# A change to a kernel

A Trainium2 kernel in Tile. Each change is traced through the code before it is run; then its result is given, and at the end why.

## The inputs

From the reference program:

~~~python
D_MODEL = 1024
BATCH = 1
SEQ = 1024
DEPTH = 1
CTX_LEN = 256
GRID_W = 64
EPS = 1e-6
HG_HEADS = 4
HG_DK = 128
HG_DV = 128
HG_KEY_WIDTH = HG_HEADS * HG_DK
HG_WIDTH = HG_HEADS * HG_DV
HG_CHUNK = 16
CM_CHUNK = 128
CM_GROUPS = 4
CM_WIDTH = 512
CM_GROUP_DIM = CM_WIDTH // CM_GROUPS
ROWS_PER_CHUNK = CM_CHUNK // GRID_W
SPLIT_IDX = (HG_KEY_WIDTH, 2 * HG_KEY_WIDTH, 3 * HG_KEY_WIDTH, 3 * HG_KEY_WIDTH + HG_WIDTH,
             3 * HG_KEY_WIDTH + 2 * HG_WIDTH, 3 * HG_KEY_WIDTH + 2 * HG_WIDTH + 2 * CM_WIDTH)
D_IN = 3 * HG_KEY_WIDTH + 2 * HG_WIDTH + 2 * CM_WIDTH + 2 * D_MODEL
N_EXPERTS = 64
TOP_K = 8
N_EXPERT_GROUPS = 8
TOPK_GROUPS = 4
D_EXPERT = 256
D_SHARED = 256
ROUTED_SCALE = 2.5
MOE_BLOCK = 256
kernel_name = 'hybrid_hgrn2_chunkmlp_moe_prefix_dit'
_drawn_inputs = setup_inputs
def setup_inputs(seed: int = 0) -> dict:
    key = jax.random.key(seed)
    ks = jax.random.split(key, 26)
    def nrm(k, shape, scale):
        return jax.random.normal(k, shape, jnp.float32) * scale
    def gain(k, shape):
        return 1.0 + nrm(k, shape, 0.05)
    D = D_MODEL
    return {
        'x': nrm(ks[0], (BATCH, SEQ, D), 1.0),
        'c': nrm(ks[1], (BATCH, D), 1.0),
        'ctx': nrm(ks[2], (BATCH, CTX_LEN, D), 1.0),
        'c_ctx': nrm(ks[3], (D,), 1.0),
        'w_ada': nrm(ks[4], (DEPTH, D, 6 * D), 0.5 * D ** -0.5),
        'b_ada': nrm(ks[5], (DEPTH, 6 * D), 0.02),
        'g_pre_mix': gain(ks[6], (DEPTH, D)),
        'g_post_mix': gain(ks[7], (DEPTH, D)),
        'g_pre_ffn': gain(ks[8], (DEPTH, D)),
        'g_post_ffn': gain(ks[9], (DEPTH, D)),
        'w_in': nrm(ks[10], (DEPTH, D, D_IN), D ** -0.5),
        'lb_logits': nrm(ks[11], (2, DEPTH + 1, HG_KEY_WIDTH), 0.1),
        'g_hgrn_out': gain(ks[12], (DEPTH, HG_DV)),
        'cm_ln_g': gain(ks[13], (DEPTH, CM_WIDTH)),
        'cm_ln_b': nrm(ks[14], (DEPTH, CM_WIDTH), 0.02),
        'w_spatial': nrm(ks[15], (DEPTH, CM_GROUPS, CM_CHUNK, CM_CHUNK), CM_CHUNK ** -0.5),
        'b_spatial': 1.0 + nrm(ks[16], (DEPTH, CM_CHUNK, CM_GROUPS), 0.1),
        'w_branch_a': nrm(ks[17], (DEPTH, HG_WIDTH, D), HG_WIDTH ** -0.5),
        'w_branch_b': nrm(ks[18], (DEPTH, CM_WIDTH, D), CM_WIDTH ** -0.5),
        'w_out': nrm(ks[19], (DEPTH, D, D), D ** -0.5),
        'w_router': nrm(ks[20], (DEPTH, D, N_EXPERTS), D ** -0.5),
        'b_router': nrm(ks[21], (DEPTH, N_EXPERTS), 0.01),
        'w_expert_gu': nrm(ks[22], (DEPTH, N_EXPERTS, D, 2 * D_EXPERT), D ** -0.5),
        'w_expert_down': nrm(ks[23], (DEPTH, N_EXPERTS, D_EXPERT, D), D_EXPERT ** -0.5),
        'w_shared_gu': nrm(ks[24], (DEPTH, D, 2 * D_SHARED), D ** -0.5),
        'w_shared_down': nrm(ks[25], (DEPTH, D_SHARED, D), D_SHARED ** -0.5),
    }
def setup_inputs(seed=0):
    import zlib
    import numpy as np
    out = dict(_drawn_inputs(seed))
    spreads = {}
    factors = {'ctx': 8.0, 'c_ctx': 8.0, 'g_post_ffn': 3.779, 'lb_logits': 6.965, 'cm_ln_b': 4.69}
    for name, (base, spread) in spreads.items():
        noise = np.random.default_rng([zlib.crc32(name.encode()), seed]).standard_normal(out[name].shape)
        drawn = base * np.exp(spread * noise) if base else spread * noise
        out[name] = jnp.asarray(drawn.astype(out[name].dtype))
    for name, factor in factors.items():
        out[name] = (out[name] * factor).astype(out[name].dtype)
    return out
~~~

## The kernel

This version passes the check below. Parts that the changes do not touch are left out, as marked.

~~~python
from contextlib import ExitStack
import concourse.bass as bass
import concourse.tile as tile
from concourse import mybir
from concourse.bass import ds
from concourse.masks import make_identity
from concourse._compat import with_exitstack
F32 = mybir.dt.float32
F32R = mybir.dt.float32r
F16 = mybir.dt.float16
BF16 = mybir.dt.bfloat16
I32 = mybir.dt.int32
AF = mybir.ActivationFunctionType
OP = mybir.AluOpType
AX = mybir.AxisListType
PSUM = bass.MemoryType.PSUM
DRAM = bass.MemoryType.DRAM
P = 128
D = 1024
T = 1024
L = 256
NH = 4
KB = D // P
# ... lines 24 to 27 left out
C_Q, C_FF, C_FB, C_I, C_G, C_U, C_V, C_GA, C_GB = 0, 512, 1024, 1536, 2048, 2560, 3072, 3584, 4608
@with_exitstack
def layer(ctx: ExitStack, tc, x, c, cx, c_ctx, w_ada, b_ada, g_pre_mix, g_post_mix, g_pre_ffn, g_post_ffn, w_in,
          lb_logits, g_hgrn_out, cm_ln_g, cm_ln_b, w_spatial, b_spatial, w_branch_a, w_branch_b,
          w_out, w_router, b_router, w_expert_gu, w_expert_down, w_shared_gu, w_shared_down, out, dbg=None):
    nc = tc.nc
    V, A, G, TE, SP = nc.vector, nc.scalar, nc.gpsimd, nc.tensor, nc.sync
    x, cx = x[0], cx[0]
    w_ada, w_in, w_out = w_ada[0], w_in[0], w_out[0]
    wba, wbb = w_branch_a[0], w_branch_b[0]
    def dump(name, ap, idx=None):
        if dbg and name in dbg:
            d = dbg[name]
            SP.dma_start(d if idx is None else d[idx], ap)
    cp = ctx.enter_context(tc.tile_pool(name="const", bufs=1))
    ph1 = ExitStack()
    c1 = ph1.enter_context(tc.tile_pool(name="const1", bufs=1))
    ident = cp.tile([P, P], F32, name="ident")
    make_identity(nc, ident)
# ... lines 47 to 61 left out
    with tc.tile_pool(name="setup", bufs=1) as sp_:
# ... lines 63 to 71 left out
        V.tensor_scalar(c16i, colI, 4, None, op0=OP.arith_shift_right)
# ... lines 73 to 75 left out
        V.tensor_tensor(ge, ge, c16, op=OP.mult)
# ... lines 77 to 79 left out
        V.tensor_scalar(eye32, colF[:, 0:32], pF[:, 2:3], None, op0=OP.is_equal)
    vt = c1.tile([P, 64], F32, name="vt")
    scl = c1.tile([P, KB, 2], F32, name="scl")
    A1 = c1.tile([P, KB, 2], F32, name="A1")
    B1 = c1.tile([P, KB, 2], F32, name="B1")
    lbp = c1.tile([P, 8], F32, name="lbp")
    lbm = c1.tile([P, 8], F32, name="lbm")
    gout = c1.tile([P, 1], F32, name="gout")
    def rsqrt(pool, ss, n, mul, nm):
        v = pool.tile([P, n], F32, name=f"rv{nm}", tag="rv", bufs=3)
        i = pool.tile([P, n], I32, name=f"ri{nm}", tag="ri", bufs=3)
        y = pool.tile([P, n], F32, name=f"ry{nm}", tag="ry", bufs=4)
        t = pool.tile([P, n], F32, name=f"rt{nm}", tag="rt", bufs=3)
        V.tensor_scalar(v, ss, mul, EPS, op0=OP.mult, op1=OP.add)
        V.tensor_scalar(i, v.bitcast(I32), 1, None, op0=OP.arith_shift_right)
        V.tensor_scalar(y.bitcast(I32), i, -1.0, float(0x5F3759DF), op0=OP.mult, op1=OP.add)
        for _ in range(3):
            V.tensor_tensor(t, y, y, op=OP.mult)
            V.scalar_tensor_tensor(t, t, -0.5, v, op0=OP.mult, op1=OP.mult)
            V.scalar_tensor_tensor(y, t, 1.5, y, op0=OP.add, op1=OP.mult)
        return y
    def split(h, l, src, heng="act"):
        if heng == "act":
            A.copy(h, src)
        else:
            V.tensor_copy(h, src)
        V.tensor_sub(l, src, h.bitcast(F32))
    def mm3(ps, terms):
        n = len(terms)
        for i, (ah, al, bh, bl) in enumerate(terms):
            TE.matmul(ps, ah, bh, start=(i == 0), stop=False)
            TE.matmul(ps, ah, bl, start=False, stop=False)
# ... lines 112 to 136 stand in the diff
    sg_ = t2("sg_", (P, 16))
    A.activation(sg_, vt[:, 0:16], AF.Sigmoid)
    V.tensor_tensor(scl.rearrange("p k s -> p s k"), vt[:, 0:16].rearrange("p (s k) -> p s k", s=2),
                    sg_.rearrange("p (s k) -> p s k", s=2), op=OP.mult)
    lbv = vt[:, 40:56].rearrange("p (a b k) -> p a b k", a=2, b=2)
    lm = t2("lm", (P, 8))
    lmv = lm.rearrange("p (a k) -> p a k", a=2)
    V.tensor_tensor(lmv, lbv[:, :, 0, :], lbv[:, :, 1, :], op=OP.max)
    le = t2("le", (P, 2, 8))
    for b in range(2):
        V.tensor_tensor(le[:, b].rearrange("p (a k) -> p a k", a=2), lbv[:, :, b, :], lmv, op=OP.subtract)
    A.activation(le, le, AF.Exp)
    V.tensor_tensor(lm, le[:, 0], le[:, 1], op=OP.add)
# ... lines 150 to 170 stand in the diff
            for hf in range(2):
                xq = t2(f"x{sn}{i}{hf}")
# ... lines 173 to 179 stand in the diff
            xt.append(xs)
        rs = rsqrt(pp, ss[:, 0:nt], nt, 1.0 / D, f"x{sn}")
# ... lines 182 to 187 stand in the diff
        else:
            hs2 = [t2(f"hh{sn}{k}", (P, 2, 256), F32R) for k in range(KB // 2)]
            ls2 = [t2(f"hl{sn}{k}", (P, 2, 256), F32R) for k in range(KB // 2)]
            hs = [hs2[k // 2][:, k % 2] for k in range(KB)]
            ls = [ls2[k // 2][:, k % 2] for k in range(KB)]
        for k in range(KB):
            pt = ptr(f"pt{sn}{k}")
            for i in range(nt):
                TE.transpose(pt[:, i * P:(i + 1) * P], xt[i][k // 4][:, (k % 4) * P:(k % 4 + 1) * P], ident)
            f = t2(f"f{sn}{k}")
            A.activation(f[:, 0:n], pt[:, 0:n], AF.Identity, bias=B1[:, k, s:s + 1], scale=A1[:, k, s:s + 1])
            V.tensor_copy(hs[k], f[:, 0:n])
            V.tensor_sub(ls[k], f[:, 0:n], hs[k].bitcast(F32))
# ... lines 201 to 213 stand in the diff
    def narrow(w, col, nm, nk=KB):
        raw = pp.tile([P, nk, P], F32, name=f"wr{nm}", tag="wr", bufs=3)
        SP.dma_start(raw, w[:, col:col + P].rearrange("(k p) f -> p k f", p=P))
        h = pp.tile([P, nk, P], F32R, name=f"wh{nm}", tag="wh", bufs=2)
        l = pp.tile([P, nk, P], F32R, name=f"wl{nm}", tag="wl", bufs=2)
        split(h, l, raw)
        return h, l
    def tokrows(w, si, i, nm):
        ps = pmm(f"ps{nm}")
        mm3(ps, [(hh[si][k][:, i * P:(i + 1) * P], hl[si][k][:, i * P:(i + 1) * P], w[k][0], w[k][1])
                 for k in range(KB)])
        return ps
    def featrows(hw, si, nm):
        n = 512 if si < 2 else 256
# ... lines 228 to 244 stand in the diff
            n = 512 if si < 2 else 256
            ps = featrows(hw, si, f"{nm}{h}{si}")
            s = pj(f"s{nm}{h}{si}", n)
            A.activation(s, ps, AF.Sigmoid)
            if nm[0] == "f":
                m = pj(f"m{nm}{h}{si}", n)
                A.activation(m, ps, AF.Sigmoid, scale=-1.0)
                r[nm, si] = (s, m)
            else:
                V.tensor_tensor(s, s, ps, op=OP.mult)
                r[nm, si] = s
    def proj(h):
        r = {}
        for nm, col in (("q", C_Q), ("f0", C_FF), ("f1", C_FB), ("g", C_G)):
            project(nm, col, h, (0, 1), r)
        return r
    def bc16(ap):
        return ap
    def gates(h, d, si, pr):
        n = 512 if si < 2 else 256
        nsb, nch = n // P, n // 16
        sp, sm = pr[f"f{d}", si]
        ix = d * 4 + h
        lbP, lbM = lbp[:, ix:ix + 1], lbm[:, ix:ix + 1]
        nm = f"{h}{d}{si}"
        A.activation(sp, sp, AF.Ln, bias=lbP, scale=lbM)
        cc = t2(f"cc{nm}", (P, n))
        if d == 0:
            V.tensor_tensor_scan(cc, smask[:, 0:n], sp, 0.0, op0=OP.mult, op1=OP.add)
        else:
            V.tensor_tensor_scan(cc[:, ::-1], smask[:, 0:n], sp[:, ::-1], 0.0, op0=OP.mult, op1=OP.add)
        ch = lambda a: a.rearrange("p (c j) -> p c j", j=16)
# ... lines 277 to 279 left out
        X = pp.tile([P, 4 * nch + nsb], F32, name=f"X{nm}", tag="X", bufs=8)
        In = pp.tile([P, nch], F32, name=f"In{nm}", tag="In", bufs=2)
# ... lines 282 to 290 left out
        V.tensor_tensor(b8(FK), tot.unsqueeze(2).broadcast_to((P, nsb, 8)), In8, op=OP.subtract)
# ... lines 292 to 294 left out
        if need:
            V.tensor_tensor(FQ, In, Tl, op=OP.subtract)
            p3 = In8[:, :, 3 if d == 0 else 4].unsqueeze(2).broadcast_to((P, nsb, 4))
            kh = slice(0, 4) if d == 0 else slice(4, 8)
            qh = slice(4, 8) if d == 0 else slice(0, 4)
# ... lines 300 to 305 left out
            A.activation(X, X, AF.Exp)
        else:
            A.activation(X[:, nch:2 * nch], FK, AF.Exp)
            A.activation(Xt, Xt, AF.Exp)
        bc = lambda a: a.unsqueeze(2).broadcast_to((P, nch, 16))
        e = t2(f"el{nm}", (P, n))
        V.tensor_tensor(ch(e), bc(Tl), c3, op=OP.subtract)
        A.activation(e, e, AF.Exp)
        V.scalar_tensor_tensor(e, sm, lbM, e, op0=OP.mult, op1=OP.mult)
        ke = e
        kI = t2(f"kI{nm}", (P, n))
        V.tensor_tensor(ch(kI), ch(ke), bc(FK), op=OP.mult)
        r = dict(kI=kI, tot=Xt)
        if need:
            q = pr["q", si]
# ... lines 321 to 323 left out
            A.activation(kd, dm, AF.Exp, scale=-1.0)
            A.activation(dm, dm, AF.Exp)
            A.activation(cc, cc, AF.Exp)
            V.scalar_tensor_tensor(kd, sm, lbM, kd, op0=OP.mult, op1=OP.mult)
# ... lines 328 to 344 left out
    def kTrans(h, d, si, g):
        nsb = 4 if si < 2 else 2
        pt = ptr(f"pk{h}{d}{si}")
        for s in range(nsb):
            TE.transpose(pt[:, s * P:(s + 1) * P], g["kI"][:, s * P:(s + 1) * P], ident)
        kt = t2(f"kt{h}{d}{si}", (P, nsb * P))
        A.copy(kt, pt[:, 0:nsb * P])
        return kt
    def scores(h, si, gf, gb):
        at = phg(f"at{h}{si}")
        dp = phg(f"dp{h}{si}", (P, 2, 4, 32))
# ... lines 356 to 376 left out
        A.copy(at_s, at)
        dg = t2(f"dg{h}{si}", (P, 2, 4, 32))
        G.memset(dg[:, 0], 0.0)
        e4 = eye32.unsqueeze(1).broadcast_to((P, 4, 32))
        V.copy_predicated(dg[:, 0], e4, dp[:, 1])
        V.tensor_tensor(dg[:, 0], dg[:, 0], dp[:, 0], op=OP.add)
        A.copy(dg[:, 1], dp[:, 1])
        av = at_s.rearrange("p (s b j) -> p s b j", s=4, b=4)
        m = lambda t: t.rearrange("p (b j) -> p b j", b=4).unsqueeze(1).broadcast_to((P, 4, 4, 32))
        dv = lambda i: dg[:, i].unsqueeze(2).broadcast_to((P, 4, 4, 32))
        V.copy_predicated(av, m(triF), dv(0))
        V.copy_predicated(av, m(lowS), dv(1))
        return at_s
    dr = ctx.enter_context(tc.tile_pool(name="dram", bufs=1, space=DRAM))
    asp = dr.tile([512, T], F32, name="asp")
    marks = {}
    def hgrn(h, pr):
        g, kt = {}, {}
        hs = slice(h * P, (h + 1) * P)
        ats = []
        for si in range(2):
            for d in range(2):
                g[d, si] = gates(h, d, si, pr)
                kt[d, si] = kTrans(h, d, si, g[d, si])
            ats.append(scores(h, si, g[0, si], g[1, si]))
        S = {}
        for d in range(2):
            for si in range(2):
                S[d, si] = t2(f"S{h}{d}{si}")
            lat = [(i // 4, i % 4) for i in range(8)]
            if d == 1:
                lat = lat[::-1]
            si, b = lat[0]
# ... lines 410 to 416 stand in the diff
                prev = o
        for si in range(2):
            po = phg(f"po{h}{si}")
            for b in range(4):
                bs = slice(b * P, (b + 1) * P)
                TE.matmul(po[:, bs], ats[si][:, bs], v_lat[si * 4 + b][:, hs], start=True, stop=False)
                TE.matmul(po[:, bs], g[0, si]["qI"][:, bs], S[0, si][:, bs], start=False, stop=False)
                TE.matmul(po[:, bs], g[1, si]["qI"][:, bs], S[1, si][:, bs], start=False, stop=True)
            on = t2(f"on{h}{si}")
            ss = pp.tile([P, 4], F32, name=f"hss{h}{si}", tag="hss", bufs=2)
            for b in range(4):
                bs = slice(b * P, (b + 1) * P)
                A.activation(on[:, bs], po[:, bs], AF.Square, accum_out=ss[:, b:b + 1])
            rs = rsqrt(pp, ss, 4, 1.0 / P, f"h{h}{si}")
            for b in range(4):
                bs = slice(b * P, (b + 1) * P)
                V.tensor_scalar(on[:, bs], po[:, bs], rs[:, b:b + 1], None, op0=OP.mult)
            pt = ptr(f"pa{h}{si}")
            for b in range(4):
                bs = slice(b * P, (b + 1) * P)
                TE.transpose(pt[:, bs], on[:, bs], ident)
            a = on
            V.scalar_tensor_tensor(a, pt, gout, pr["g", si], op0=OP.mult, op1=OP.mult)
            dump("aT", a, (hs, slice(si * 512, si * 512 + 512)))
            marks['asp'] = SP.dma_start(asp[hs, si * 512:si * 512 + 512], a)
    s_ctx = {}
    def context():
        for h in range(NH):
            for d in range(2):
                r = {}
                project(f"f{d}", (C_FF, C_FB)[d], h, (2,), r)
                g = gates(h, d, 2, r)
                kt = kTrans(h, d, 2, g)
# ... lines 450 to 456 stand in the diff
                    else:
                        V.scalar_tensor_tensor(st, prev, g["tot"][:, b:b + 1], pu, op0=OP.mult, op1=OP.add)
                    prev = st
                s_ctx[h, d] = st
                dump("sctx", st, d * 4 + h)
    bT = {}
    def spatial():
        wst = t2("wst", (P, 4, P))
        bzp = phg("bzp", (P, 4, P))
        bbc = t2("bbc")
        SP.dma_start(bbc, cm_ln_b[0:1, :].broadcast_to((P, 512)))
        bsc = pp.tile([P, 4], F32, name="bsc", tag="bsc")
        SP.dma_start(bsc, b_spatial[0])
        wsp = t2("wsp", (P, 4, P))
        SP.dma_start(wsp, w_spatial[0].rearrange("g p q -> p g q"))
        pw = ptr("pw", (P, 4, P))
        for g in range(4):
            TE.transpose(pw[:, g], wsp[:, g], ident)
        A.copy(wst, pw)
        for g in range(4):
            dg = t2(f"bsd{g}", (P, P))
            V.tensor_scalar(dg, ident, bsc[:, g:g + 1], None, op0=OP.mult)
            TE.matmul(bzp[:, g], bbc[:, g * P:(g + 1) * P], wst[:, g], start=True, stop=False)
# ... lines 480 to 486 stand in the diff
                ps = tokrows(wv, si, i, f"cv{si}{i}")
                va = t2(f"va{si}{i}")
                A.activation(va, ps, AF.Gelu_apprx_tanh)
                st = pp.tile([P, 6], F32, name=f"bst{si}{i}", tag="bst", bufs=2)
                ag = pp.tile([P, 2], F32, name=f"bag{si}{i}", tag="bag", bufs=2)
                V.bn_stats(st, va)
                V.bn_aggr(ag, st)
                rs = rsqrt(pp, ag[:, 1:2], 1, 1.0, f"l{si}{i}")
                V.tensor_scalar(va, va, ag[:, 0:1], rs, op0=OP.subtract, op1=OP.mult)
                vn.append(va)
        for g in range(4):
            hw = narrow(w_in, C_U + g * P, f"u{g}")
            for si in range(2):
                pz = phg(f"pz{g}{si}")
                for i in range(4):
                    TE.matmul(pz[:, i * P:(i + 1) * P], vn[si * 4 + i][:, g * P:(g + 1) * P], wst[:, g], start=True, stop=True)
                z = t2(f"z{g}{si}")
                V.scalar_tensor_tensor(z.rearrange("p (n q) -> p n q", n=4), pz.rearrange("p (n q) -> p n q", n=4),
                                       vt[:, 56 + g:57 + g], bz[:, g].unsqueeze(1).broadcast_to((P, 4, P)),
                                       op0=OP.mult, op1=OP.add)
                ps = featrows(hw, si, f"u{g}{si}")
                u = t2(f"u{g}{si}")
                A.activation(u, ps, AF.Gelu_apprx_tanh)
                V.tensor_tensor(z, z, u, op=OP.mult)
                bh, bl = t2(f"bh{g}{si}", dt=F32R), t2(f"bl{g}{si}", dt=F32R)
                split(bh, bl, z)
                dump("bT", z, (slice(g * P, (g + 1) * P), slice(si * 512, si * 512 + 512)))
                bT[g, si] = (bh, bl)
    ysp = dr.tile([D, T], F32, name="ysp")
    def branch_b():
        for j in range(KB):
            wg = narrow(w_in, C_GB + j * P, f"gb{j}")
            wb = narrow(wbb, j * P, f"bb{j}", 4)
            for si in range(2):
                ps = featrows(wg, si, f"gb{j}{si}")
                s = t2(f"sgb{j}{si}")
                A.activation(s, ps, AF.Sigmoid)
# ... lines 524 to 557 stand in the diff
                split(yh, yl, s)
                yT[j, si] = (yh, yl)
    arow = dr.tile([4, D], F32, name="arow")
    def ada_rows():
        for m in range(8):
            co = 2048 + m * 512
            acc = t2(f"ac{m}")
            for kp in range(4):
                raw = pp.tile([P, 2, 512], F32, name=f"wr_ad{m}{kp}", tag="wr", bufs=3)
                SP.dma_start(raw, w_ada[kp * 256:(kp + 1) * 256, co:co + 512].rearrange("(k p) f -> p k f", p=P))
                for j in range(2):
                    sk = scl[:, kp * 2 + j, 0:1]
                    if kp + j == 0:
                        V.tensor_scalar(acc, raw[:, j], sk, None, op0=OP.mult)
                    else:
                        V.scalar_tensor_tensor(acc, raw[:, j], sk, acc, op0=OP.mult, op1=OP.add)
            ps = ptr(f"pad{m}")
            TE.matmul(ps, ones, acc, start=True, stop=True)
            bb = pp.tile([P, 512], F32, name=f"bad{m}", tag="bb", bufs=1)
            SP.dma_start(bb, b_ada[0:1, co:co + 512].broadcast_to((P, 512)))
            o = acc
            V.tensor_tensor(o, ps, bb, op=OP.add)
            gv = {0: g_post_mix, 2: g_pre_ffn, 3: g_post_ffn}.get(m // 2)
            if gv is not None:
                gb = bb
                SP.dma_start(gb, gv[0:1, (m % 2) * 512:(m % 2 + 1) * 512].broadcast_to((P, 512)))
                V.scalar_tensor_tensor(o, o, 1.0 if m // 2 == 2 else 0.0, gb, op0=OP.add, op1=OP.mult)
            SP.dma_start(arow[m // 2:m // 2 + 1, (m % 2) * 512:(m % 2 + 1) * 512], o[0:1, :])
    def arow_load(dst, i):
        SP.dma_start(dst, arow[i:i + 1, :].broadcast_to((P, D)))
    HX = D + NE
    h2x = dr.tile([T, HX], F32, name="h2x")
    x1d = dr.tile([T, D], F32, name="x1d")
# ... lines 591 to 597 stand in the diff
                r = pp.tile([P, D], F32, name=f"arow{i}", tag=tg, bufs=2)
                arow_load(r, i)
                l += [r[:, 0:512], r[:, 512:1024]]
        wo = []
        for k in range(KB):
            raw = pp.tile([P, 2, 512], F32, name=f"wro{k}", tag="wr", bufs=3)
            SP.dma_start(raw, w_out[k * P:(k + 1) * P, :].rearrange("p (h f) -> p h f", h=2))
            hs = []
            for hf in range(2):
                h, l = t2(f"woh{k}{hf}", dt=F32R), t2(f"wol{k}{hf}", dt=F32R)
                split(h, l, raw[:, hf])
                hs.append((h, l))
            wo.append(hs)
        wr = pj("wrt").rearrange("p (k e) -> p k e", k=KB)
        with tc.issue_after(mk):
            SP.dma_start(wr, w_router[0].rearrange("(k p) e -> p k e", p=P))
        zt = t2("zt")
# ... lines 615 to 624 stand in the diff
            sq = pj(f"ysq{i}")
            for hf in range(2):
                A.activation(sq, ps[hf], AF.Square, accum_out=s2[:, hf:hf + 1])
# ... lines 628 to 679 stand in the diff
    idx = cp.tile([P, NTT], I32, name="idx")
    eid = cp.tile([P, NE], I32, name="eid")
    rank = cp.tile([P, NE], F32, name="rank")
    ove = cp.tile([P, NOV], I32, name="ove")
    ovs = cp.tile([P, NOV], F32, name="ovs")
    novi = cp.tile([P, 1], I32, name="novi")
    def rtile(nm, shape, dt=F32, tag=None):
        return rp.tile(list(shape), dt, name=nm, tag=tag or nm)
    small = rps.tile([P, 512], F32, name="small")
    soff = [0]
    def rpsum(rows, cols):
        o = soff[0]
        soff[0] += cols
        return small[0:rows, o:o + cols]
    F = KB * NE
    brb = rtile("brb", (P, NE))
    SP.dma_start(brb, b_router[0:1, :].broadcast_to((P, NE)))
    sel = rtile("sel", (P, KB, NE))
    V.tensor_tensor(sel, sc, brb.unsqueeze(1).broadcast_to((P, KB, NE)), op=OP.add)
    s8 = sel.rearrange("p i (g j) -> p (i g) j", j=8)
    n, hi, lo = 4, None, None
    ah, bh_ = s8[:, :, 0:4], s8[:, :, 4:8]
    hi = rtile("hi4", (P, 64, 4))
    lo = rtile("lo4", (P, 64, 4))
    V.tensor_tensor(hi, ah, bh_, op=OP.max)
    V.tensor_tensor(lo, ah, bh_, op=OP.min)
    for n in (2, 1):
        h_, l_, m_ = rtile(f"hi{n}", (P, 64, n)), rtile(f"lo{n}", (P, 64, n)), rtile(f"mi{n}", (P, 64, n))
        V.tensor_tensor(h_, hi[:, :, 0:n], hi[:, :, n:2 * n], op=OP.max)
        V.tensor_tensor(m_, hi[:, :, 0:n], hi[:, :, n:2 * n], op=OP.min)
        V.tensor_tensor(l_, lo[:, :, 0:n], lo[:, :, n:2 * n], op=OP.max)
        V.tensor_tensor(l_, l_, m_, op=OP.max)
# ... lines 712 to 720 left out
    V.tensor_tensor(ga_, gb_, ga_, op=OP.is_lt)
# ... lines 722 to 725 left out
    V.tensor_tensor(gt, o_, m_, op=OP.is_gt)
    V.tensor_tensor(eq, o_, m_, op=OP.is_equal)
    V.tensor_tensor(eq, eq, ltm.unsqueeze(1).broadcast_to(r4), op=OP.mult)
    V.tensor_tensor(gt, gt, eq, op=OP.add)
# ... lines 730 to 732 left out
    V.tensor_scalar(gm, gr, 4.0, None, op0=OP.is_lt)
# ... lines 734 to 742 left out
    V.tensor_tensor(mask, rep, sm_, op=OP.not_equal)
# ... lines 744 to 753 left out
    pos = rps.tile([P, KB, NE], F32, name="pos")
    TE.matmul(pos, ust, mbf, start=True, stop=False)
# ... lines 756 to 770 left out
    V.tensor_scalar(rd, ident[0:NE, 0:NE], rc, None, op0=OP.mult)
# ... lines 772 to 779 left out
    TE.matmul(pei, ebc, psl, start=True, stop=True)
    V.tensor_copy(eid, pei)
    def stairs(dst, tmp, first, f):
        for n_, nn in enumerate(STEPS):
# ... lines 784 to 789 left out
    V.tensor_scalar(bas, bas, 128.0, None, op0=OP.mult)
    V.tensor_scalar(cap, cap, 128.0, None, op0=OP.mult)
    ov, ovi, nb, ob = rtile("ov", (P, NE)), rtile("ovi", (P, NE), I32), rtile("nb", (P, NE)), rtile("ob", (P, NE))
    V.tensor_tensor(ov, cnt, cap, op=OP.subtract)
    V.tensor_scalar(ovi, ov, 0.0, 127.0, op0=OP.max, op1=OP.add)
    V.tensor_scalar(ovi, ovi, 7, None, op0=OP.arith_shift_right)
    V.tensor_copy(nb, ovi)
    V.tensor_tensor_scan(ob, one_r, nb, 0.0, op0=OP.mult, op1=OP.add)
    V.tensor_copy(novi[:, 0:1], ob[:, NE - 1:NE])
    V.tensor_tensor(ob, ob, nb, op=OP.subtract)
    jmp = rtile("jmp", (P, NE))
    V.tensor_scalar(jmp, ob, 128.0, float(NT_STATIC * 128), op0=OP.mult, op1=OP.add)
    V.tensor_tensor(jmp, jmp, cap, op=OP.subtract)
    V.tensor_tensor(jmp, jmp, bas, op=OP.subtract)
    bt = lambda a: a.unsqueeze(1).broadcast_to((P, KB, NE))
    dst = rtile("dst", (P, KB, NE), tag="gt")
    V.tensor_tensor(dst, pos, bt(cap), op=OP.is_ge)
    V.tensor_tensor(dst, dst, bt(jmp), op=OP.mult)
    V.tensor_tensor(dst, dst, bt(bas), op=OP.add)
    V.scalar_tensor_tensor(dst, pos, 1.0, dst, op0=OP.add, op1=OP.add)
    V.tensor_tensor(dst, dst, mask, op=OP.mult)
# ... lines 811 to 816 left out
    V.tensor_scalar(d2, di, 7, None, op0=OP.arith_shift_right)
    V.tensor_copy(da, d2)
    V.tensor_scalar(d2, di, 127, None, op0=OP.bitwise_and)
# ... lines 820 to 822 left out
    V.tensor_scalar(tid, tid, 1.0, None, op0=OP.add)
# ... lines 824 to 828 left out
    for i in range(KB):
        for k in range(8):
            j = i * 8 + k
            ba = rp.tile([P, NTT], F16, name=f"oa{j}", tag="oa", bufs=4)
            bb = rp.tile([P, P], F16, name=f"ob{j}", tag="obx", bufs=4)
# ... lines 834 to 837 left out
    V.tensor_scalar(dmy, pF[:, 0:1], float(T + 1), None, op0=OP.add)
    emp = rtile("emp", (P, NTT))
    V.tensor_scalar(emp, pix, 0.0, dmy, op0=OP.is_equal, op1=OP.mult)
# ... lines 841 to 850 left out
    V.tensor_tensor(jg, jg, jl, op=OP.mult)
    poe = rpsum(P, NOV)
    TE.matmul(poe, ebc, jg, start=True, stop=True)
# ... lines 854 to 857 left out
    TE.matmul(pos_, rbc, jg, start=True, stop=True)
    V.tensor_copy(ovs, pos_)
    ws = rtile("ws", (P, KB, NE), tag="eq")
    V.tensor_tensor(ws, sc, mask, op=OP.mult)
# ... lines 862 to 864 left out
    V.tensor_scalar(wsum, wsum, 2.5, None, op0=OP.mult)
    V.tensor_tensor(ws, ws, wsum.unsqueeze(2).broadcast_to((P, KB, NE)), op=OP.mult)
    SP.dma_start(h2x[:, D:HX].rearrange("(i p) e -> p i e", p=P), ws)
    dump("idx", idx)
    dump("eid", eid)
    dump("ws", ws)
    dump("novi", novi)
    NG = 3
    gxs = [ep.tile([P, HX], F32, name=f"gx{i}") for i in range(NG)]
    for t in gxs:
        G.memset(t, 0.0)
    epsg = lambda nm: eps.tile([P, 512], F32, name=nm, tag="g", bufs=2)
    epst = lambda nm: eps.tile([P, 512], F32, name=nm, tag="t", bufs=2)
    epsd = lambda nm: eps.tile([P, 512], F32, name=nm, tag="d", bufs=2)
    def load_expert(gu, down, nm):
        wg, wd = [], {}
        for kp in range(6):
            raw = ep.tile([P, 2, 512], F32, name=f"er{nm}{kp}", tag="er", bufs=7)
            if kp < 4:
                last = SP.dma_start(raw, gu(kp * 256, 256).rearrange("o (k p) f -> p (o k) f", p=P))
            else:
                last = SP.dma_start(raw, down((kp - 4) * P, P).rearrange("o p (h f) -> p (o h) f", h=2))
            h = ep.tile([P, 2, 512], F32R, name=f"eh{nm}{kp}", tag="eh", bufs=12)
            l = ep.tile([P, 2, 512], F32R, name=f"el{nm}{kp}", tag="el", bufs=12)
            split(h, l, raw)
            for j in range(2):
                if kp < 4:
                    wg.append((h[:, j], l[:, j]))
                else:
                    wd[kp - 4, j] = (h[:, j], l[:, j])
        marks[nm] = last.ins
# ... lines 896 to 899 left out
    def ffn_up(gx, wg, nm):
        xh, xl = [], []
        for hf in range(2):
            pt = epst(f"px{nm}{hf}")
            for k in range(4):
                TE.transpose(pt[:, k * P:(k + 1) * P], gx[:, hf * 512 + k * P:hf * 512 + (k + 1) * P], ident)
            h = ep.tile([P, 4, P], F32R, name=f"xh{nm}{hf}", tag="xh", bufs=4)
            l = ep.tile([P, 4, P], F32R, name=f"xl{nm}{hf}", tag="xl", bufs=4)
            split(h, l, pt.rearrange("p (k t) -> p k t", k=4))
# ... lines 909 to 912 left out
        a = ep.tile([P, 256], F32, name=f"sw{nm}", tag="sw", bufs=2)
        A.activation(a, pg[:, 0:256], AF.Silu)
        V.tensor_tensor(a, a, pg[:, 256:512], op=OP.mult)
        return a
    def ffn_down(a, wd, scale, nm):
        pt = epst(f"pt{nm}")
        for k in range(2):
            TE.transpose(pt[:, k * P:(k + 1) * P], a[:, k * P:(k + 1) * P], ident)
        ah = ep.tile([P, 2, P], F32R, name=f"swh{nm}", tag="swh", bufs=2)
        al = ep.tile([P, 2, P], F32R, name=f"swl{nm}", tag="swl", bufs=2)
        p2 = pt[:, 0:256].rearrange("p (k t) -> p k t", k=2)
        A.copy(ah, p2)
        V.tensor_tensor(al, p2, ah.bitcast(F32), op=OP.subtract)
        y = ep.tile([P, D], F32, name=f"y{nm}", tag="y", bufs=2)
        for hf in range(2):
            pd = epsd(f"pd{nm}{hf}")
            mm3(pd, [(ah[:, k], al[:, k]) + wd[k, hf] for k in range(2)])
            A.activation(y[:, hf * 512:hf * 512 + 512], pd, AF.Copy, scale=scale)
        return y
    gcount = [0]
    def tile_up(icol, slot, wg, nm):
        gx = gxs[gcount[0] % NG]
        gcount[0] += 1
        G.indirect_dma_start(out=gx, out_offset=None, in_=h2x, in_offset=bass.IndirectOffsetOnAxis(ap=icol, axis=0),
                             bounds_check=T - 1, oob_is_err=False)
        wt = ep.tile([P, 1], F32, name=f"wt{nm}", tag="wt", bufs=4)
        wj = ep.tile([P, NE], F32, name=f"wj{nm}", tag="wj", bufs=2)
        V.scalar_tensor_tensor(wj, rank, slot, gx[:, D:HX], op0=OP.is_equal, op1=OP.mult, accum_out=wt)
# ... lines 941 to 953 left out
    for i in range(8):
        gx = gxs[i % NG]
        SP.dma_start(gx[:, 0:D], h2x[i * P:(i + 1) * P, 0:D])
        a = ffn_up(gx, swg, f"s{i}")
        flush(0)
        pend.append(lambda i=i, a=a: shared_down(i, a))
    rt.close()
    ntile = [1 + sum(s < n_ for n_ in STEPS) for s in range(NE)]
    first = [sum(ntile[:s]) for s in range(NE)]
    heavy, light = list(range(0, 32)), list(range(32, 64))
    order = [s for p_ in zip(heavy, light) for s in p_]
    for n_, s in enumerate(order):
        with tc.issue_after(marks[f"{order[n_ - 2]}" if n_ > 1 else "s"]):
            reg = SP.value_load(eid[0:1, s:s + 1], min_val=0, max_val=NE - 1)
        wg, wd = dyn_expert(reg, f"{s}")
        for j in range(ntile[s]):
# ... lines 970 to 972 left out
            pend.append(lambda ic=ic, a=a, wt=wt, wd=wd, nm=f"{s}_{j}": tile_down(ic, a, wt, wd, nm))
    flush(0)
    nov = nc.values_load(novi[0:1, 0:1], min_val=0, max_val=NOV)
    with tc.For_i(0, nov, 1) as it:
        reg = SP.value_load(ove[0:1, ds(it, 1)], min_val=0, max_val=NE - 1)
        wg, wd = dyn_expert(reg, "o")
        ic = ep.tile([P, 1], I32, name="ic")
        V.tensor_copy(ic, idx[:, ds(it + NT_STATIC, 1)])
        so = ep.tile([P, 1], F32, name="so")
        V.tensor_copy(so, ovs[:, ds(it, 1)])
        a, wt = tile_up(ic, so, wg, "o")
        tile_down(ic, a, wt, wd, "o")
    ex.close()
    with tc.tile_pool(name="fin", bufs=1) as fp:
        g2 = fp.tile([P, D], F32, name="g2")
        arow_load(g2, 3)
        for i in range(8):
            rs_ = slice(i * P, (i + 1) * P)
            f = fp.tile([P, D], F32, name=f"f{i}", tag="f", bufs=3)
            SP.dma_start(f, acc[rs_])
            dump("f", f, rs_)
            x1 = fp.tile([P, D], F32, name=f"fx{i}", tag="fx", bufs=3)
            SP.dma_start(x1, x1d[rs_])
            sq = fp.tile([P, D], F32, name=f"fq{i}", tag="fq", bufs=2)
            ss = fp.tile([P, 1], F32, name=f"fs{i}", tag="fs", bufs=2)
            A.activation(sq, f, AF.Square, accum_out=ss)
            rs = rsqrt(fp, ss, 1, 1.0 / D, f"f{i}")
            V.scalar_tensor_tensor(f, f, rs, g2, op0=OP.mult, op1=OP.mult)
            V.tensor_tensor(f, f, x1, op=OP.add)
            SP.dma_start(out[0, rs_], f)
_INS = ["x", "c", "ctx", "c_ctx", "w_ada", "b_ada", "g_pre_mix", "g_post_mix", "g_pre_ffn", "g_post_ffn", "w_in",
        "lb_logits", "g_hgrn_out", "cm_ln_g", "cm_ln_b", "w_spatial", "b_spatial", "w_branch_a", "w_branch_b",
        "w_out", "w_router", "b_router", "w_expert_gu", "w_expert_down", "w_shared_gu", "w_shared_down"]
def kernel(**inputs):
    import numpy as _np
    import concourse.bacc as _bacc
    from concourse.bass_utils import run_bass_kernel_spmd as _run
    nc = _bacc.Bacc("TRN2", target_bir_lowering=False, num_devices=1)
    arrays, args = {}, []
    for name in _INS:
        a = _np.ascontiguousarray(inputs[name])
# ... lines 1014 to 1020 stand in the diff
~~~

## The check

Each version is built for the chip and then run in the instruction-level simulator with its race detector on. The run must end, and the outputs must be finite and agree with the reference within bounds. A version can fail by a data race, a semaphore race, a deadlock, NaN or inf, wrong values, a read of memory that it has not written, or a refusal by the build. The simulator fills memory that was never written with NaN and refuses most reads of bytes that still belong to an earlier tile. Tile gives a tile its slot at its first write; tiles of one tag take their slots in the order in which the code first writes them, while other ready work may be reordered; a deadlock over slots is found when the kernel is built.

## Change 1, to the kernel above

~~~diff
--- before.py
+++ after.py
@@ -112,25 +112,29 @@
             TE.matmul(ps, al, bh, start=False, stop=(i == n - 1))
     pp = ph1.enter_context(tc.tile_pool(name="p1", bufs=1))
     psp = ph1.enter_context(tc.tile_pool(name="ps1", bufs=1, space=PSUM))
-    NT2 = 65
+    NT2 = 62
     N4 = 2
     def t2(nm, shape=(P, 512), dt=F32):
         return pp.tile(list(shape), dt, name=nm, tag="t2", bufs=NT2)
+    def pj(nm, n=512, dt=F32):
+        return pp.tile([P, n], dt, name=nm, tag="pj", bufs=17)
+    def sm(nm, n):
+        return pp.tile([P, n], F32, name=nm, tag="sm", bufs=8)
     def pmm(nm, shape=(P, 512)):
-        return psp.tile(list(shape), F32, name=nm, tag="mm", bufs=3)
+        return psp.tile(list(shape), F32, name=nm, tag="mm", bufs=4)
     def ptr(nm, shape=(P, 512)):
         return psp.tile(list(shape), F32, name=nm, tag="tr", bufs=2)
     def phg(nm, shape=(P, 512)):
-        return psp.tile(list(shape), F32, name=nm, tag="hg", bufs=3)
+        return psp.tile(list(shape), F32, name=nm, tag="hg", bufs=2)
     vrow = t2("vrow", (64, P))
-    SP.dma_start(vrow[0:8], c.rearrange("o (k p) -> (o k) p", p=P))
-    SP.dma_start(vrow[8:16], c_ctx.rearrange("(k p) -> k p", p=P))
-    SP.dma_start(vrow[16:24], g_pre_mix.rearrange("o (k p) -> (o k) p", p=P))
-    SP.dma_start(vrow[24:40], b_ada[:, 0:2048].rearrange("o (k p) -> (o k) p", p=P))
-    SP.dma_start(vrow[40:56], lb_logits.rearrange("a b (k p) -> (a b k) p", p=P))
-    SP.dma_start(vrow[56:60], cm_ln_g.rearrange("o (k p) -> (o k) p", p=P))
-    SP.dma_start(vrow[60:64], cm_ln_b.rearrange("o (k p) -> (o k) p", p=P))
-    SP.dma_start(gout, g_hgrn_out.rearrange("o p -> p o"))
+    A.dma_start(vrow[0:8], c.rearrange("o (k p) -> (o k) p", p=P))
+    A.dma_start(vrow[8:16], c_ctx.rearrange("(k p) -> k p", p=P))
+    A.dma_start(vrow[16:24], g_pre_mix.rearrange("o (k p) -> (o k) p", p=P))
+    A.dma_start(vrow[24:40], b_ada[:, 0:2048].rearrange("o (k p) -> (o k) p", p=P))
+    A.dma_start(vrow[40:56], lb_logits.rearrange("a b (k p) -> (a b k) p", p=P))
+    A.dma_start(vrow[56:60], cm_ln_g.rearrange("o (k p) -> (o k) p", p=P))
+    A.dma_start(vrow[60:64], cm_ln_b.rearrange("o (k p) -> (o k) p", p=P))
+    A.dma_start(gout, g_hgrn_out.rearrange("o p -> p o"))
     pv = ptr("pv", (P, 64))
     TE.transpose(pv, vrow, ident[0:64, 0:64])
     V.tensor_copy(vt, pv)
@@ -150,21 +154,30 @@
     V.reciprocal(lm, lm)
     V.tensor_tensor(lbp, le[:, 0], lm, op=OP.mult)
     V.tensor_scalar(lbm, lbp, -1.0, 1.0, op0=OP.mult, op1=OP.add)
-    pada = phg("pada", (P, 16, 2))
-    for j in range(16):
-        wa = pp.tile([P, KB, P], F32, name=f"wa{j}", tag="wr", bufs=3)
-        SP.dma_start(wa, w_ada[:, j * P:(j + 1) * P].rearrange("(k p) f -> p k f", p=P))
-        for k in range(KB):
-            TE.matmul(pada[:, j], wa[:, k], scl[:, k], start=(k == 0), stop=(k == KB - 1))
-    for s in range(2):
-        V.tensor_tensor(B1[:, :, s], pada[:, 0:8, s], vt[:, 24:32], op=OP.add)
-        V.tensor_tensor(A1[:, :, s], pada[:, 8:16, s], vt[:, 32:40], op=OP.add)
-        V.scalar_tensor_tensor(A1[:, :, s], A1[:, :, s], 1.0, vt[:, 16:24], op0=OP.add, op1=OP.mult)
+    mrow = [t2(f"mrow{m}", (2, 512)) for m in range(4)]
+    def ada_first(ms):
+        for m in ms:
+            ps = phg(f"pad_{m}", (2, 512))
+            for k in range(KB):
+                wa = pj(f"wa{m}{k}")
+                SP.dma_start(wa, w_ada[k * P:(k + 1) * P, m * 512:(m + 1) * 512])
+                TE.matmul(ps, scl[:, k], wa, start=(k == 0), stop=(k == KB - 1))
+            A.copy(mrow[m], ps)
+    def ada_cols(hf):
+        pada = ptr(f"pada{hf}", (P, 2, 4, 2))
+        ks = slice(hf * 4, hf * 4 + 4)
+        for w_ in range(2):
+            for j in range(4):
+                TE.transpose(pada[:, w_, j], mrow[w_ * 2 + hf][:, j * P:(j + 1) * P], ident[0:2, 0:2])
+        for s in range(2):
+            V.tensor_tensor(B1[:, ks, s], pada[:, 0, :, s], vt[:, 24 + hf * 4:28 + hf * 4], op=OP.add)
+            V.tensor_tensor(A1[:, ks, s], pada[:, 1, :, s], vt[:, 32 + hf * 4:36 + hf * 4], op=OP.add)
+            V.scalar_tensor_tensor(A1[:, ks, s], A1[:, ks, s], 1.0, vt[:, 16 + hf * 4:20 + hf * 4], op0=OP.add, op1=OP.mult)
     SEG = [("a", x, 0, 4, 0), ("b", x, 512, 4, 0), ("c", cx, 0, 2, 1)]
     hh, hl = [], []
-    for si, (sn, src, r0, nt, s) in enumerate(SEG):
-        n = nt * P
-        ss = t2(f"ss{sn}", (P, 4))
+    def seg_norm(si):
+        sn, src, r0, nt, s = SEG[si]
+        ss = sm(f"ss{sn}", 4)
         xt = []
         for i in range(nt):
             xs = []
@@ -173,7 +186,7 @@
                 SP.dma_start(xq, src[r0 + i * P:r0 + (i + 1) * P, hf * 512:(hf + 1) * 512])
                 xs.append(xq)
             sq = t2(f"sq{sn}{i}")
-            s2 = t2(f"s2{sn}{i}", (P, 2))
+            s2 = sm(f"s2{sn}{i}", 2)
             for hf in range(2):
                 A.activation(sq, xs[hf], AF.Square, accum_out=s2[:, hf:hf + 1])
             V.tensor_tensor(ss[:, i:i + 1], s2[:, 0:1], s2[:, 1:2], op=OP.add)
@@ -182,6 +195,10 @@
         for i in range(nt):
             for hf in range(2):
                 G.tensor_scalar(xt[i][hf], xt[i][hf], rs[:, i:i + 1], None, op0=OP.mult)
+        return xt
+    def seg_mod(si, xt):
+        sn, src, r0, nt, s = SEG[si]
+        n = nt * P
         if nt == 4:
             hs = [t2(f"hh{sn}{k}", (P, 512), F32R) for k in range(KB)]
             ls = [t2(f"hl{sn}{k}", (P, 512), F32R) for k in range(KB)]
@@ -201,13 +218,19 @@
             dump("hT", f[:, 0:n], (slice(k * P, (k + 1) * P), slice([0, 512, 1024][si], [0, 512, 1024][si] + n)))
         hh.append(hs)
         hl.append(ls)
-    def wide(col, nm):
+    xt0 = seg_norm(0)
+    ada_first((0, 2))
+    ada_cols(0)
+    ada_first((1, 3))
+    ada_cols(1)
+    seg_mod(0, xt0)
+    def wide(col, nm, al):
         r = []
         for kp in range(4):
             raw = pp.tile([P, 2, 512], F32, name=f"wr{nm}{kp}", tag="wr", bufs=3)
             SP.dma_start(raw, w_in[kp * 256:(kp + 1) * 256, col:col + 512].rearrange("(k p) f -> p k f", p=P))
             for j in range(2):
-                h, l = t2(f"w{nm}h{kp}{j}", dt=F32R), t2(f"w{nm}l{kp}{j}", dt=F32R)
+                h, l = al(f"w{nm}h{kp}{j}", dt=F32R), al(f"w{nm}l{kp}{j}", dt=F32R)
                 split(h, l, raw[:, j])
                 r.append((h, l))
         return r
@@ -228,17 +251,20 @@
         ps = pmm(f"ps{nm}")
         mm3(ps[:, 0:n], [(hw[0][:, k], hw[1][:, k], hh[si][k], hl[si][k]) for k in range(KB)])
         return ps[:, 0:n]
-    wi = wide(C_I, "i")
+    wi = wide(C_I, "i", pj)
     vv = []
-    for si, i in [(0, 0), (0, 1), (0, 2), (0, 3), (1, 0), (1, 1), (1, 2), (1, 3), (2, 0), (2, 1)]:
-        ps = tokrows(wi, si, i, f"v{si}{i}")
-        t = t2(f"v{si}{i}")
-        A.copy(t, ps)
-        vv.append(t)
-        dump("v", t, slice(len(vv) * P - P, len(vv) * P))
+    def values(si):
+        for i in range(SEG[si][3]):
+            ps = tokrows(wi, si, i, f"v{si}{i}")
+            t = t2(f"v{si}{i}")
+            A.copy(t, ps)
+            vv.append(t)
+            dump("v", t, slice(len(vv) * P - P, len(vv) * P))
+    values(0)
+    for si in (1, 2):
+        seg_mod(si, seg_norm(si))
+        values(si)
     v_lat, v_ctx = vv[0:8], vv[8:10]
-    def pj(nm, n=512):
-        return pp.tile([P, n], F32, name=nm, tag="pj", bufs=14)
     def project(nm, col, h, segs, r):
         hw = narrow(w_in, col + h * P, f"{nm}{h}{segs[0]}")
         for si in segs:
@@ -410,7 +436,7 @@
             prev = S[d, si][:, b * P:(b + 1) * P]
             V.tensor_copy(prev, s_ctx[h, d])
             for (si, b), (so, bo) in zip(lat[:-1], lat[1:]):
-                pu = phg(f"pu{h}{d}{si}{b}", (P, P))
+                pu = ptr(f"pu{h}{d}{si}{b}", (P, P))
                 TE.matmul(pu, kt[d, si][:, b * P:(b + 1) * P], v_lat[si * 4 + b][:, hs], start=True, stop=True)
                 o = S[d, so][:, bo * P:(bo + 1) * P]
                 V.scalar_tensor_tensor(o, prev, g[d, si]["tot"][:, b:b + 1], pu, op0=OP.mult, op1=OP.add)
@@ -450,7 +476,7 @@
                 prev = None
                 st = pp.tile([P, P], F32, name=f"sx{h}{d}", tag="sx", bufs=8)
                 for b in ((0, 1) if d == 0 else (1, 0)):
-                    pu = phg(f"pux{h}{d}{b}", (P, P))
+                    pu = ptr(f"pux{h}{d}{b}", (P, P))
                     TE.matmul(pu, kt[:, b * P:(b + 1) * P], v_ctx[b][:, h * P:(h + 1) * P], start=True, stop=True)
                     if prev is None:
                         V.tensor_copy(st, pu)
@@ -480,7 +506,7 @@
             TE.matmul(bzp[:, g], ones, dg, start=False, stop=True)
         bz = t2("bz", (P, 4, P))
         A.copy(bz, bzp)
-        wv = wide(C_V, "cv")
+        wv = wide(C_V, "cv", t2)
         vn = []
         for si in range(2):
             for i in range(4):
@@ -524,34 +550,37 @@
                 pb = pmm(f"pb{j}{si}")
                 mm3(pb, [(wb[0][:, g], wb[1][:, g]) + bT[g, si] for g in range(4)])
                 V.tensor_tensor(s, s, pb, op=OP.mult)
-                SP.dma_start(ysp[j * P:(j + 1) * P, si * 512:si * 512 + 512], s)
+                marks["ysp"] = SP.dma_start(ysp[j * P:(j + 1) * P, si * 512:si * 512 + 512], s)
     yT = {}
-    def branch_a():
-        sga = {}
+    gsp = dr.tile([D, T], F32, name="gsp")
+    def gates_a():
         for j in range(KB):
             wg = narrow(w_in, C_GA + j * P, f"ga{j}")
             for si in range(2):
                 ps = featrows(wg, si, f"ga{j}{si}")
                 s = t2(f"sga{j}{si}")
                 A.activation(s, ps, AF.Sigmoid)
-                sga[j, si] = s
+                SP.dma_start(gsp[j * P:(j + 1) * P, si * 512:si * 512 + 512], s)
+    def branch_a():
         aT = []
-        for h in range(NH):
-            for si in range(2):
-                a = t2(f"a{h}{si}")
-                SP.dma_start(a, asp[h * P:(h + 1) * P, si * 512:si * 512 + 512])
-                ah, al = t2(f"ah{h}{si}", dt=F32R), t2(f"al{h}{si}", dt=F32R)
-                split(ah, al, a)
-                aT.append((ah, al))
+        mk = marks["ysp"].ins
+        with tc.issue_after(mk):
+            for h in range(NH):
+                for si in range(2):
+                    a = t2(f"a{h}{si}")
+                    SP.dma_start(a, asp[h * P:(h + 1) * P, si * 512:si * 512 + 512])
+                    ah, al = t2(f"ah{h}{si}", dt=F32R), t2(f"al{h}{si}", dt=F32R)
+                    split(ah, al, a)
+                    aT.append((ah, al))
         for j in range(KB):
             wa = narrow(wba, j * P, f"ba{j}", 4)
             for si in range(2):
-                yb = pj(f"yb{j}{si}")
-                with tc.issue_after(marks["asp"].ins):
+                yb, s = pj(f"yb{j}{si}"), pj(f"sga_{j}{si}")
+                with tc.issue_after(mk):
                     SP.dma_start(yb, ysp[j * P:(j + 1) * P, si * 512:si * 512 + 512])
+                    SP.dma_start(s, gsp[j * P:(j + 1) * P, si * 512:si * 512 + 512])
                 pa = pmm(f"pba{j}{si}")
                 mm3(pa, [(wa[0][:, h], wa[1][:, h]) + aT[h * 2 + si] for h in range(NH)])
-                s = sga[j, si]
                 V.tensor_tensor(s, s, pa, op=OP.mult)
                 V.tensor_tensor(s, s, yb, op=OP.add)
                 yh, yl = t2(f"yh{j}{si}", dt=F32R), t2(f"yl{j}{si}", dt=F32R)
@@ -591,7 +620,7 @@
     acc = dr.tile([T + P, D], F32, name="acc")
     sc = cp.tile([P, KB, NE], F32, name="sc")
     def second():
-        mk = marks["asp"].ins
+        mk = marks["ysp"].ins
         P1, B2, A2 = [], [], []
         with tc.issue_after(mk):
             for i, (l, tg) in enumerate(((P1, "wh"), (B2, "wl"), (A2, "wh"))):
@@ -615,10 +644,10 @@
         V.memset(zt, 0.0)
         for hf in range(2):
             SP.dma_start(acc[T:T + P, hf * 512:hf * 512 + 512], zt)
-        for i in range(8):
+        def project_out(i):
             si, b = i // 4, i % 4
             bs = slice(b * P, (b + 1) * P)
-            ps = [pmm(f"po{i}0"), phg(f"po{i}1")]
+            ps = [pmm(f"po{i}{hf}") for hf in range(2)]
             for hf in range(2):
                 mm3(ps[hf], [(yT[k, si][0][:, bs], yT[k, si][1][:, bs]) + wo[k][hf] for k in range(KB)])
             s2 = pp.tile([P, 2], F32, name=f"ys{i}", tag="ys", bufs=2)
@@ -628,52 +657,63 @@
             V.tensor_tensor(s2[:, 0:1], s2[:, 0:1], s2[:, 1:2], op=OP.add)
             rs = rsqrt(pp, s2[:, 0:1], 1, 1.0 / D, f"y{i}")
             s3 = pp.tile([P, 2], F32, name=f"yt{i}", tag="yt", bufs=2)
-            x1 = []
+            h2 = []
             for hf in range(2):
+                cs = slice(hf * 512, hf * 512 + 512)
                 xi = pj(f"xi{i}{hf}")
                 with tc.issue_after(mk):
-                    SP.dma_start(xi, x[i * P:(i + 1) * P, hf * 512:hf * 512 + 512])
+                    SP.dma_start(xi, x[i * P:(i + 1) * P, cs])
                 x1h = pj(f"x1{i}{hf}")
                 V.scalar_tensor_tensor(x1h, ps[hf], rs, P1[hf], op0=OP.mult, op1=OP.mult)
                 V.tensor_tensor(x1h, x1h, xi, op=OP.add)
-                SP.dma_start(x1d[i * P:(i + 1) * P, hf * 512:hf * 512 + 512], x1h)
+                SP.dma_start(x1d[i * P:(i + 1) * P, cs], x1h)
                 A.activation(sq, x1h, AF.Square, accum_out=s3[:, hf:hf + 1])
-                x1.append(x1h)
+                h2.append(x1h)
             V.tensor_tensor(s3[:, 0:1], s3[:, 0:1], s3[:, 1:2], op=OP.add)
             rs = rsqrt(pp, s3[:, 0:1], 1, 1.0 / D, f"z{i}")
+            for hf in range(2):
+                cs = slice(hf * 512, hf * 512 + 512)
+                V.scalar_tensor_tensor(h2[hf], h2[hf], rs, A2[hf], op0=OP.mult, op1=OP.mult)
+                V.tensor_tensor(h2[hf], h2[hf], B2[hf], op=OP.add)
+                SP.dma_start(h2x[i * P:(i + 1) * P, cs], h2[hf])
+                dump("h2", h2[hf], (slice(i * P, (i + 1) * P), cs))
+            return h2
+        def route_in(i, h2):
             pr = phg(f"pr{i}", (P, NE))
             for hf in range(2):
-                h2 = x1[hf]
-                V.scalar_tensor_tensor(h2, x1[hf], rs, A2[hf], op0=OP.mult, op1=OP.mult)
-                V.tensor_tensor(h2, h2, B2[hf], op=OP.add)
-                SP.dma_start(h2x[i * P:(i + 1) * P, hf * 512:hf * 512 + 512], h2)
-                dump("h2", h2, (slice(i * P, (i + 1) * P), slice(hf * 512, hf * 512 + 512)))
                 pt = ptr(f"ph{i}{hf}")
                 for k in range(4):
-                    TE.transpose(pt[:, k * P:(k + 1) * P], h2[:, k * P:(k + 1) * P], ident)
+                    TE.transpose(pt[:, k * P:(k + 1) * P], h2[hf][:, k * P:(k + 1) * P], ident)
                 f = pj(f"h2T{i}{hf}")
                 A.copy(f, pt)
                 for k in range(4):
                     TE.matmul(pr, f[:, k * P:(k + 1) * P], wr[:, hf * 4 + k], start=(hf + k == 0), stop=(hf == 1 and k == 3))
             A.activation(sc[:, i], pr, AF.Sigmoid)
+        prev = None
+        for i in range(8):
+            cur = project_out(i)
+            if prev:
+                route_in(i - 1, prev)
+            prev = cur
+        route_in(7, prev)
+    pr = proj(0)
     context()
+    for h in range(NH):
+        hgrn(h, pr)
+        pr = proj(h + 1) if h + 1 < NH else None
+    gates_a()
     spatial()
-    pr = proj(0)
     branch_b()
-    for h in range(NH):
-        nx = proj(h + 1) if h + 1 < NH else None
-        hgrn(h, pr)
-        pr = nx
     ada_rows()
     branch_a()
     second()
     ph1.close()
     ex = ExitStack()
-    ep = ex.enter_context(tc.tile_pool(name="ex", bufs=1))
-    eps = ex.enter_context(tc.tile_pool(name="eps", bufs=1, space=PSUM))
+    ep = ex.enter_context(tc.tile_pool(name="ex", bufs=1, reuse_waits="tile"))
+    eps = ex.enter_context(tc.tile_pool(name="eps", bufs=1, space=PSUM, reuse_waits="tile"))
     rt = ExitStack()
-    rp = rt.enter_context(tc.tile_pool(name="route", bufs=1))
-    rps = rt.enter_context(tc.tile_pool(name="rps", bufs=1, space=PSUM))
+    rp = rt.enter_context(tc.tile_pool(name="route", bufs=1, reuse_waits="tile"))
+    rps = rt.enter_context(tc.tile_pool(name="rps", bufs=1, space=PSUM, reuse_waits="tile"))
     kp_ = cp
     NOV = 64
     NTT = NT_STATIC + NOV
@@ -1014,7 +1054,7 @@
         arrays[f"in_{name}_dram"] = a
         args.append(nc.dram_tensor(f"in_{name}_dram", a.shape, mybir.dt.from_np(a.dtype), kind="ExternalInput").ap())
     args.append(nc.dram_tensor("out_0_dram", (1, T, D), F32, kind="ExternalOutput").ap())
-    with tile.TileContext(nc) as tc:
+    with tile.TileContext(nc, schedule_with_timeline_sim=True) as tc:
         layer(tc, *args)
     r = _run(nc, [arrays], core_ids=[0])
     return r.results[0]["out_0_dram"]
~~~

### Trace

**Step 1. The diff in order.**
- NT2 goes 65 to 62. `pj` moves up with bufs 17 (was 14), tag `sm` has bufs 8, PSUM is `mm` 4, `tr` 2, `hg` 2.
- The eight setup loads move from `SP` to `A`.
- The modulation product becomes rows `mrow` (2 x 512), transposed by `ada_cols` into `A1`, `B1`.
- The segment loop is split into `seg_norm` and `seg_mod`; `ss` and `s2` move to `sm`.
- `wide` takes an allocator: `pj` for `wi`, `t2` for `wv`. `values(si)` follows each segment.
- `pu` and `pux` move from `hg` to `tr`.
- `gates_a` spills sigmoid gates to DRAM `gsp`; `branch_a` reloads them into `pj`. The mark becomes `marks["ysp"]`.
- `second` is split into `project_out` and `route_in`, with PSUM `po` both in `mm`.
- The call order is now proj(0), context, hgrn, gates_a, spatial, branch_b, ada_rows, branch_a, second.
- Later pools get `reuse_waits="tile"`; TileContext gets `schedule_with_timeline_sim=True`.

**Step 2. PSUM and SBUF totals.** Banks: 4 + 2 + 2 = 8 before the switch to `eps`/`rps`, the same as 3 + 2 + 3. SBUF: t2 falls by 3 x 2048 = 6144 bytes, pj grows by 3 x 2048 = 6144, and `sm` adds eight small slots. Growth is a few hundred bytes at most.

**Step 3. The ada rows.** `TE.matmul(ps, scl[:, k], wa, ...)` has lhsT [128, 2] and rhs [128, 512], giving [2, 512] in one bank. `A.copy(mrow[m], ps)` writes all of it. With m = 0, 1 the rows hold columns 0..1023 (shift), m = 2, 3 hold the scale. `mrow[w_ * 2 + hf]` for hf = 0 picks m 0 and 2, which `ada_first((0, 2))` has written; hf = 1 picks 1 and 3. The transpose gives [128, 2], and `pada` is 16 fp32 columns. `vt` columns 24 + 4hf and 32 + 4hf match the old 24:32 and 32:40. The k loop opens and closes one group at a time in each bank. Values agree.

**Step 4. Setup loads on `A`.** The Trainium skill's DMA page lists ACT as a legal HWDGE issuer for plain copies. `TE.transpose(pv, vrow, ...)` depends on all seven writes, which cover rows 0..63. Tile orders it. Closed.

**Step 5. pj with `wi`.** `wide(C_I, "i", pj)` writes 4 x 2 x 2 = 16 tiles, at most 17. They live until `values(2)`. Between them `seg_norm`, `seg_mod` and `values` take only t2, sm and rsqrt tags, so nothing in pj waits on them. `proj(0)` then takes q 2, f0 4, f1 4, g 2 = 12. `context` adds 2 at a time: 14, or 16 with overlap. Each later `proj(h + 1)` comes after `hgrn(h, pr)`, so 12 tiles wait on 12 that are already consumed in the code. No cycle here.

**Step 6. t2 early on.** hh/hl for segments a and b take 16 each, c takes 4 + 4 = 8, and values take 10: 50. While b is normalised, the live set is 16 + 4 values + 8 x tiles + 1 sq, then 16 more: 45. Below 62. In `hgrn` the fixed part is 32 + 8 = 40 plus local tiles; lines 321 to 344 are left out, so that count cannot be formed and is not used.

**Step 7. t2 in `spatial`.** Live: hh/hl a and b 32, `wst`, `bz` 2, `wv` 16, `vn` up to 8. The last `va` is written after the last matmul on `wv`, so the peak is about 57. The old order also held `v_lat` (8), giving 32 + 8 + 2 + 16 + 7 = 65, exactly the old NT2. The reorder makes room here. For g = 3, si = 1: 32 + 14 + 4 and at most 10 more = 60. Fits 62.

**Step 8. t2 in `branch_b` and `branch_a`.** `branch_b` holds 32 + 16 for bT + s. After it hh/hl are dead, because `gates_a` ran earlier. `branch_a` holds aT 16. `yh, yl = t2(...), t2(...)` over j = 0..7 and si = 0, 1 makes 8 x 2 x 2 = 32 tiles of 2 KiB. Total 48, so it fits; then aT is released and 32 remain in `yT`.

**Step 9. t2 in `second`.** Does the weight split still fit beside `yT`? `h, l = t2(f"woh{k}{hf}", dt=F32R), t2(f"wol{k}{hf}", dt=F32R)` runs for k = 0..7 and hf = 0, 1: 8 x 2 x 2 = 32 tiles. Trip k = 0 takes live t2 tiles from 32 to 36, k = 3 to 48, k = 6 to 60. At k = 7, hf = 0 takes slots 61 and 62. hf = 1 asks for a 63rd and 64th while only 62 exist.

**Step 10. Can one of the 62 be freed first?** A `yT[k, 0]` tile is last read by `project_out(3)`, and a `yT[k, 1]` tile by `project_out(7)`. Each wo tile is last read by `project_out(7)`. Even `project_out(0)` cannot finish: its hf = 1 product ends with `wo[7][1]`, which is `woh71` and `wol71`, exactly the tiles without a slot. The `split` writing them waits for a release; every release needs matmuls that read them. `zt` comes later in the tag and cannot help. Reordering ready work removes none of the 64 simultaneous lifetimes.

**Step 11. Reconcile with the old constant.** The old count was 32 + 32 + 1 for `zt` = 65 = NT2. The sizing was exact, and the change moved `sga` and `wi` out of t2 but left yT and wo in it, both drawn through unchanged `t2` calls. The tag is short by two slots on every schedule.

**Step 12. Remaining places.** `gsp` is written in full by `gates_a` (8 x 2 blocks) before `branch_a` reads it, through Tile-tracked DRAM tiles. `marks["ysp"]` is set in `branch_b`, before its uses. `pmm` po pairs use 2 of 4 banks per i, and `route_in(i - 1)` uses `hg` and `tr`. In pj, wr 1, previous h2 2, h2T 2, and the current sq, xi and x1 remain well under 17. The meaning of the two new builder arguments is not shown and is given no weight.

**Step 13. Weighing.** The spill, the row layout and the PSUM moves close. The t2 tag has 62 slots against 64 tiles that must coexist in `second`, independent of timing. The forecast is that the build finds a slot deadlock at the last `wo` tiles, before any simulation.

Verdict before the run: it deadlocks (chance of passing: 4 in 100).

### Result

The version deadlocked.

~~~text
DeadlockException: Deadlock detected!
Tile woh71_7366 (needed by I-7368, InstTensorCopy from kernel.py::103) is waiting for a slot of tag 't2' of pool 'p1' (bufs=62); all of that tag's slots are held by woh00_7292, woh01_7296, woh10_7302, woh11_7306, woh20_7312, woh21_7316, woh30_7322, woh31_7326, woh40_7332, woh41_7336, woh50_7342, woh51_7346, woh60_7352, woh61_7356, woh70_7362, wol00_7293, wol01_7297, wol10_7303, wol11_7307, wol20_7313, wol21_7317, wol30_7323, wol31_7327, wol40_7333, wol41_7337, wol50_7343, wol51_7347, wol60_7353, wol61_7357, wol70_7363, yh00_6893, yh01_6916, yh10_6945, yh11_6968, yh20_6997, yh21_7020, yh30_7049 [cut]
Tile po20_7618 (needed by I-7620, InstMatmult from kernel.py::110) is waiting for a slot of tag 'mm' of pool 'ps1' (bufs=4); all of that tag's slots are held by po00_7376, po01_7377, po10_7485, po11_7486.
If the tiles on a line above must be live at the same time, raise bufs= for their tag or give some of them another tag.
  line 1057, in kernel: with tile.TileContext(nc, schedule_with_timeline_sim=True) as tc:
~~~

## Trying a fix

Steps 9 to 11 found this: `woh71` waits on `t2`, bufs=62, whose holders (list cut) are `wo` and `yh`/`yl` tiles; the `po20` line follows. `NT2 = 62` set it off. A repair must move at least two long-lived tiles; `pj` has spare slots in `second`.

~~~diff
--- before.py
+++ after.py
@@ -634,5 +634,6 @@
             hs = []
             for hf in range(2):
-                h, l = t2(f"woh{k}{hf}", dt=F32R), t2(f"wol{k}{hf}", dt=F32R)
+                al = pj if k == KB - 1 else t2
+                h, l = al(f"woh{k}{hf}", dt=F32R), al(f"wol{k}{hf}", dt=F32R)
                 split(h, l, raw[:, hf])
                 hs.append((h, l))
~~~

`t2` then holds 32 `yT`, 28 `wo` and `zt`: 61 of 62. `pj` keeps four `wo` tiles and `wrt`; at most nine rotating tiles (`sq`, two `xi`, two `x1`, two previous `h2`, two `h2T`) make 14 of 17. SBUF does not grow. What remains is a fault after `second` that the deadlock hid, for instance around `reuse_waits`, whose meaning is not printed. Passing is likely. Chance of passing: 83 in 100.

The patched version passed the check.

The pass confirms that the shortage is cured, with no explicit order added and `NT2 = 62` kept; the patched version was not run on a chip. It gives up four of the `pj` slots while `wo` lives. "must move" is too strong: `NT2 = 64` would also supply the slots, if SBUF has room. "at most nine" counts one trip's tiles; with reordering others can linger, and a later tile then waits.

## Why change 1 failed

The rule, which the message's own advice bears out: tiles that must live at the same time need as many slots as their tag has such tiles. Before the change, 65 slots of `t2` covered the 32 tiles of `yT`, the 32 of `wo`, and `zt`. Moving `wi` to `pj` freed slots only in an earlier phase; `second()` still needed its full count.

On a chip. The build stops while the instructions are being ordered, so no program exists and nothing reaches a chip.

The trace in hindsight. The trace's forecast was right, and by the real cause. Steps 9 and 10 decided it, and the run of the patched version agrees: with four tiles off the tag, the build and the simulation both went through.

Step 11's "moved `sga` and `wi` out of t2" is right for `wi`, but `gates_a` still draws `sga` with `t2(f"sga{j}{si}")`; there the tile is spilled to `gsp`, and only the reload uses `pj`.

Step 6 left the `hgrn` count open over left-out lines, and Step 12 gave the new builder arguments no weight. The pass shows that neither stopped the patched version. Step 6 also calls lines 321 to 344 left out, though lines 324 to 327 are printed; those four make no new tile.

Step 5's "only t2, sm and rsqrt tags" leaves out the PSUM tags `tr` in `seg_mod` and `mm` in `values`; neither is `pj`, so no `pj` tile is taken there.

To carry over. When a tag's `bufs` is lowered, recount every phase that draws from it, here `yT` plus `wo` in `second()`, and check whether any release can come before the last tile is written.
